# A change to a kernel

A Trainium2 kernel in Tile. Each change is traced through the code before it is run; then its result is given, and at the end why.

## The inputs

From the reference program:

~~~python
D_MODEL = 1024
BATCH = 1
SEQ = 512
DEPTH = 2
GRID_W = 64
CTX_LEN = 256
D_MIX = D_MODEL
N_MIXERS = 4
GROUP_W = D_MIX // N_MIXERS
N_PARTS = 10
D_IN = N_PARTS * GROUP_W
CONV_A_K = 31
DIFF_HEADS = 4
DIFF_DQK = GROUP_W // (2 * DIFF_HEADS)
DIFF_DV = 2 * DIFF_DQK
ROPE_HALF = DIFF_DQK // 2
ROPE_BASE = 10000.0
Q_BLOCK = 128
CHUNK = 128
SG_GROUPS = 4
SG_DIM = GROUP_W // SG_GROUPS
CONV_D_K = 3
D_FF = 4 * D_MODEL
EPS = 1e-6
kernel_name = 'hybrid_parallel_group_dit_block'
_drawn_inputs = setup_inputs
def setup_inputs(seed: int = 0) -> dict:
    key = jax.random.key(seed)
    ks = jax.random.split(key, 32)
    def nrm(k, shape, scale):
        return jax.random.normal(k, shape, jnp.float32) * scale
    def gain(k, shape):
        return 1.0 + nrm(k, shape, 0.05)
    return {
        'x': nrm(ks[0], (BATCH, SEQ, D_MODEL), 1.0),
        'c': nrm(ks[1], (BATCH, D_MODEL), 1.0),
        'ctx': nrm(ks[2], (BATCH, CTX_LEN, D_MODEL), 1.0),
        'c_ctx': nrm(ks[3], (D_MODEL,), 1.0),
        'ada_w': nrm(ks[4], (DEPTH, D_MODEL, 6 * D_MODEL), 0.5 * D_MODEL ** -0.5),
        'ada_b': nrm(ks[5], (DEPTH, 6 * D_MODEL), 0.01),
        'norm1_g': gain(ks[6], (DEPTH, D_MODEL)),
        'norm2_g': gain(ks[7], (DEPTH, D_MODEL)),
        'w_in': nrm(ks[8], (DEPTH, D_MODEL, D_IN), D_MODEL ** -0.5),
        'conv_a_w': nrm(ks[9], (DEPTH, CONV_A_K, GROUP_W), CONV_A_K ** -0.5),
        'conv_a_b': nrm(ks[10], (DEPTH, GROUP_W), 0.01),
        'ln_a_g': gain(ks[11], (DEPTH, GROUP_W)),
        'ln_a_b': nrm(ks[12], (DEPTH, GROUP_W), 0.01),
        'lam_q1': nrm(ks[13], (DEPTH, DIFF_DQK), 0.1),
        'lam_k1': nrm(ks[14], (DEPTH, DIFF_DQK), 0.1),
        'lam_q2': nrm(ks[15], (DEPTH, DIFF_DQK), 0.1),
        'lam_k2': nrm(ks[16], (DEPTH, DIFF_DQK), 0.1),
        'subln_g': gain(ks[17], (DEPTH, DIFF_DV)),
        'sg_ln_g': gain(ks[18], (DEPTH, GROUP_W)),
        'sg_ln_b': nrm(ks[19], (DEPTH, GROUP_W), 0.01),
        'sg_w': nrm(ks[20], (DEPTH, SG_GROUPS, CHUNK, CHUNK), CHUNK ** -0.5),
        'sg_b': gain(ks[21], (DEPTH, SG_GROUPS, CHUNK)),
        'conv_d_w': nrm(ks[22], (DEPTH, CONV_D_K, GROUP_W), CONV_D_K ** -0.5),
        'w_out': nrm(ks[23], (DEPTH, D_MIX, D_MODEL), D_MIX ** -0.5),
        'mlp_w1': nrm(ks[24], (DEPTH, D_MODEL, D_FF), D_MODEL ** -0.5),
        'mlp_w2': nrm(ks[25], (DEPTH, D_FF, D_MODEL), D_FF ** -0.5),
        'final_g': gain(ks[26], (D_MODEL,)),
    }
def setup_inputs(seed=0):
    import zlib
    import numpy as np
    out = dict(_drawn_inputs(seed))
    spreads = {}
    factors = {'conv_a_b': 8.0,
     'ln_a_g': 7.343,
     'ln_a_b': 64.0,
     'lam_q1': 8.0,
     'lam_k1': 27.147,
     'lam_q2': 8.0,
     'lam_k2': 8.0,
     'subln_g': 7.619,
     'sg_ln_g': 8.0,
     'sg_ln_b': 64.0,
     'sg_b': 7.574,
     'norm2_g': 3.571}
    for name, (base, spread) in spreads.items():
        noise = np.random.default_rng([zlib.crc32(name.encode()), seed]).standard_normal(out[name].shape)
        drawn = base * np.exp(spread * noise) if base else spread * noise
        out[name] = __import__('jax').numpy.asarray(drawn.astype(out[name].dtype))
    for name, factor in factors.items():
        out[name] = (out[name] * factor).astype(out[name].dtype)
    return out
~~~

## The kernel

This version passes the check below. Parts that the changes do not touch are left out, as marked.

~~~python
import heapq
import math
from contextlib import ExitStack
import concourse.bass as bass
import concourse.tile as tile
from concourse import mybir
from concourse._compat import with_exitstack
F32 = mybir.dt.float32
F32R = mybir.dt.float32r
BF16 = mybir.dt.bfloat16
AF = mybir.ActivationFunctionType
ALU = mybir.AluOpType
AX = mybir.AxisListType
PSUM = bass.MemoryType.PSUM
D = 1024
NL = 512
NC = 256
NT = NL + NC
DEPTH = 2
EPS = 1e-6
NBUF = 45
NPAD = 5
PADW = 15 + NL + 15 + NC + 15
RESERVE = 2
POOL_TAPS = 12
N_ATT = 12
ADA_GAP = (6000.0, 6000.0, 6000.0)
X_PAD = 3
N_MORE = 4
SPILL = (4, 5, 6)
SAVE_GAP = 4000.0
POOL_K = (1, 3, 5, 7)
RES_MOD = 2
SLACK = 0.0
CTX_LAG = 1
START = (0, "x", 4, 5, 1, "w", "c", 6, 7, 2, 8, 9, 3, 10, 11)
ROW0 = ("vp", "vv", "vp", "vv", "vp", "vv", "vp", "vv")
N_WT = 3
N_RAW, N_ARAW = 2, 3
S_G1, S_G2, S_CAW, S_CAB, S_LAG, S_LAB, S_CDW, S_SUB, S_ADAB = 0, 8, 16, 78, 80, 82, 84, 90, 91
N_SMALL = 91 + 48
GELU_C = 0.044715
GELU_S = math.sqrt(2.0 / math.pi)
SQ_D = 32.0 ** -0.5
K_OUT = [0, 1, 4, 5, 6, 7, 2, 3]
PRIO = {
    "weight_split": 1, "pe_main": 50, "ada_row": 45, "ada_rest": 45,
    "conv_dve": 30, "conv_pool": 30, "conv_norm": 20,
    "ev_aval": 10, "ev_agate": 10, "ev_cg": 10, "ev_xin": 10, "ev_bg": 3, "ev_u": 12, "ev_sv": 12, "ev_v": 8, "ev_qk": 8,
    "attention": 9, "attn_sub": 9, "attn_unit": 8, "attn_pv": 7, "attn_norm": 6,
    "residual": 10, "residual_ap": 14, "split_y": 2, "norm_third": 4, "norm_split": 3, "on_pool": 3, "affine": 3,
    "ev_ff": 10, "two": 14, "final_norm": 3, "group": 1, "ada_start": 2, "ada_turn": 1, "startup": 20, "cond_bcast": 7,
}
HAM_NS, HAM_COLS = 10240 / 3, 3060
class Ev:
    def __init__(self):
        self.t = None
        self.waiting = []
class Plan:
    def __init__(self):
        self.now = 0.0
        self.heap = []
        self.seq = 0
        self.prio = {}
        self.cols = {}
        self.current = 0
        self.asked = {e: [] for e in ("pe", "dve", "act", "pool")}
        self.taken = {e: False for e in self.asked}
        self.serving = {e: False for e in self.asked}
        self.taken["dma"] = False
        self.clock = {"pe": 0.0, "dve": 0.0, "act": 0.0, "pool": 0.0, "dma": 1700.0}
    def spawn(self, gen, at=None, prio=None):
        if gen not in self.prio:
            self.prio[gen] = PRIO.get(gen.__name__, self.current) if prio is None else prio
        self.seq += 1
        heapq.heappush(self.heap, (self.now if at is None else at, self.seq, gen))
    def op(self, eng, ns, lat=70.0):
        t = max(self.now, self.clock[eng]) + ns
        self.clock[eng] = t
        self.taken[eng] = False
        return t + lat
    def pe(self, cols, ns):
        w = int(max(self.now, self.clock["pe"]) / HAM_NS)
        if self.cols.get(w - 1, 0) < HAM_COLS:
            ns *= 2
        self.cols[w] = self.cols.get(w, 0) + cols
        return self.op("pe", ns, 150)
    def turn(self, eng):
        q = self.asked[eng]
        if not q and not self.taken[eng] and self.clock[eng] <= self.now:
            self.taken[eng] = True
            return
        ev = Ev()
        self.seq += 1
        heapq.heappush(q, (self.current, self.seq, ev))
        if not self.serving[eng]:
            self.serving[eng] = True
            self.spawn(self.serve(eng), prio=0)
        yield ev
    def serve(self, eng):
        while self.asked[eng]:
            if self.clock[eng] > self.now:
                yield self.clock[eng]
                continue
            if not self.taken[eng]:
                self.taken[eng] = True
                self.fire(heapq.heappop(self.asked[eng])[2])
            yield self.now
        self.serving[eng] = False
    def fire(self, ev, t=None):
        ev.t = self.now if t is None else max(t, self.now)
        for g in ev.waiting:
            self.spawn(g, ev.t)
        ev.waiting = []
    def run(self):
        while self.heap:
            t, _, g = heapq.heappop(self.heap)
            self.now = max(self.now, t)
            self.current = self.prio[g]
            try:
# ... lines 121 to 125 left out
            if isinstance(r, Ev):
                if r.t is None:
                    r.waiting.append(g)
                else:
                    self.spawn(g, max(r.t, self.now))
            else:
                self.spawn(g, max(r, self.now))
class Res:
    def __init__(self, plan, n, reserve=0, name=""):
        self.plan, self.free, self.reserve, self.name = plan, n, reserve, name
        self.queue = []
    def get(self, n=1, long=False):
        ev = Ev()
        self.queue.append((n, long, ev))
        self.serve()
        return ev
    def serve(self):
        rest = []
        for n, long, ev in self.queue:
            if self.free - n >= (self.reserve if long is True else int(long)):
                self.free -= n
                self.plan.fire(ev)
            else:
                rest.append((n, long, ev))
        self.queue = rest
    def put(self, n=1, at=None):
        def g():
            yield self.plan.now if at is None else at
            self.free += n
            self.serve()
        self.plan.spawn(g())
@with_exitstack
def hybrid_dit_kernel(
# ... lines 159 to 161 left out
    ctxT: bass.AP,
    ccol: bass.AP,
    ada0: bass.AP,
    adaT: bass.AP,
    small: bass.AP,
    fing: bass.AP,
    sgc: bass.AP,
    lamp: bass.AP,
    rope: bass.AP,
    ident: bass.AP,
    w_in: bass.AP,
    wo1: bass.AP,
# ... lines 174 to 177 left out
):
    nc = tc.nc
    P = Plan()
    const = ctx.enter_context(tc.tile_pool(name="const", bufs=1))
    ring = ctx.enter_context(tc.tile_pool(name="ring", bufs=3))
    pool = ctx.enter_context(tc.tile_pool(name="pool", bufs=NBUF))
    tiny = ctx.enter_context(tc.tile_pool(name="tiny", bufs=3))
    psp = ctx.enter_context(tc.tile_pool(name="psp", bufs=2, space=PSUM))
    ps1 = ctx.enter_context(tc.tile_pool(name="ps1", bufs=1, space=PSUM))
# ... lines 187 to 192 left out
    r_ring = Res(P, 3, name="ring")
    r_acc = Res(P, 2, name="acc")
    r_s = Res(P, 2, name="s")
    r_T = Res(P, 1, name="T")
    r_pv = Res(P, 1, name="pv")
    def buf(shape, dt=F32, name="buf"):
        return pool.tile(shape, dt, tag="u", name=name)
    def pad(name, dt=F32):
        return pool.tile([128, PADW], dt, tag="pad", bufs=NPAD, name=name)
    def bits(ap):
        return ap.bitcast(F32)
    def width(ap):
        n = 1
        for d in ap.shape[1:]:
            n *= d
        return n
    def v_tt(out, in0, in1, op):
        yield from P.turn("dve")
        nc.vector.tensor_tensor(out=out, in0=in0, in1=in1, op=op)
        return P.op("dve", 68 + 1.042 * width(out))
    def v_stt(out, in0, s, in1, op0, op1):
        yield from P.turn("dve")
        nc.vector.scalar_tensor_tensor(out=out, in0=in0, scalar=s, in1=in1, op0=op0, op1=op1)
        return P.op("dve", 130 + 1.042 * width(out))
    def v_ts(out, in0, s1, s2, op0, op1=None, psum=False):
        yield from P.turn("dve")
        if op1 is None:
            nc.vector.tensor_scalar(out=out, in0=in0, scalar1=s1, scalar2=None, op0=op0)
        else:
            nc.vector.tensor_scalar(out=out, in0=in0, scalar1=s1, scalar2=s2, op0=op0, op1=op1)
        return P.op("dve", 68 + (1.042 if psum else 0.52) * width(out))
    def v_copy(out, in_):
        yield from P.turn("dve")
        nc.vector.tensor_copy(out, in_)
        return P.op("dve", 68 + 0.52 * width(out))
    def act(out, in_, func, bias=None, scale=1.0, accum=None):
        kw = {}
        ptr = 0
        if bias is not None:
            kw["bias"] = bias
            ptr += 1
        if not isinstance(scale, float):
            ptr += 1
        if accum is not None:
            kw["accum_out"] = accum
            ptr += 1
        yield from P.turn("act")
        nc.scalar.activation(out=out, in_=in_, func=func, scale=scale, **kw)
        return P.op("act", 70 + 0.834 * width(out) + 70 * ptr)
    def a_copy(out, in_):
        yield from P.turn("act")
        nc.scalar.copy(out, in_)
        return P.op("act", (95 if width(out) > 600 else 55) + 0.834 * width(out))
    def p_tt(out, in0, in1, op):
        yield from P.turn("pool")
        nc.gpsimd.tensor_tensor(out=out, in0=in0, in1=in1, op=op)
        return P.op("pool", 100 + 2.16 * width(out) if op != ALU.pow else 300 + 165 * width(out))
    def p_ts(out, in0, s1, s2, op0, op1):
        yield from P.turn("pool")
        nc.gpsimd.tensor_scalar(out=out, in0=in0, scalar1=s1, scalar2=s2, op0=op0, op1=op1)
        return P.op("pool", 100 + 1.1 * width(out))
    def mm(out, lhsT, rhs, start, stop, ns=None):
        yield from P.turn("pe")
        nc.tensor.matmul(out, lhsT, rhs, start=start, stop=stop)
        n = width(out)
        passes = 1 if lhsT.dtype == F32R else 4
        return P.pe(n * passes, ns or max(n, 120) * passes / 2.4 + 2.5)
    def dma(out, in_, eng=None):
        (eng or nc.sync).dma_start(out=out, in_=in_)
        return P.op("dma", max(width(out) * 1.43, 60), 2300)
    id_sb = const.tile([128, 128], F32, name="id_sb")
    few = const.tile([128, 9], F32, name="few")
    ones, halves, mhalf, mean_w = few[:, 0:2], few[:, 2:4], few[:, 4:8], few[:, 8:9]
    fin_sb = const.tile([128, 8], F32, name="fin_sb")
    sc = const.tile([128, 8, 2], F32, name="sc")
    cbt = [const.tile([128, D], F32, name=f"cbt{s}") for s in range(2)]
    sm = [const.tile([128, N_SMALL], F32, name=f"sm{l}") for l in range(DEPTH)]
    md = [const.tile([128, 2, 48], F32, name=f"md{l}") for l in range(DEPTH)]
    gain1 = [const.tile([128, 2, 8], F32, name=f"gain1_{l}") for l in range(DEPTH)]
    gain2 = [const.tile([128, 2, 8], F32, name=f"gain2_{l}") for l in range(DEPTH)]
    fl = [const.tile([128, 6], F32, name=f"fl{l}") for l in range(DEPTH)]
    neglam, subg, lah = ([f[:, a:b] for f in fl] for a, b in ((0, 1), (1, 2), (2, 6)))
    caw = [sm[l][:, S_CAW:S_CAW + 62] for l in range(DEPTH)]
    X = {}
    xev = {}
    dram = ctx.enter_context(tc.tile_pool(name="dram", bufs=1, space=bass.MemoryType.DRAM))
    ysave = dram.tile([128, 8, NT], F32, name="ysave")
    xsave = dram.tile([128, 8, NL], F32, name="xsave")
    qk_dram = {(l, p): dram.tile([2, 3, 128, NT], F32, name=f"qk{l}{p}") for l in range(DEPTH) for p in range(2)}
    ev_cb = Ev()
    xp = {"n": NPAD}
    def x_get(k):
        return r_pad.get() if k >= 8 - xp["n"] else r_buf.get(1, True)
    def x_tile(k):
        return pad(f"x{k}") if k >= 8 - xp["n"] else buf([128, NT], name=f"x{k}")
    def x_put(t=None):
        r_pad.put(xp["n"], t)
        r_buf.put(8 - xp["n"], t)
        xp["n"] = X_PAD
    def cond_bcast():
        for s in range(2):
            for half in range(2):
                yield r_acc.get()
                p_ = acc_tile("acc", "cb")
                for j in range(4):
                    t = yield from mm(p_[:, j * 128:(j + 1) * 128], sc[:, half * 4 + j, s:s + 1].to_broadcast([128, 128]), id_sb,
                           True, True)
                yield t
                t = yield from a_copy(cbt[s][:, half * 512:(half + 1) * 512], p_)
                r_acc.put(1, t)
        P.fire(ev_cb, t)
    k_ev = [Ev() for _ in range(8)]
    k_left = [2] * 8
    def k_ready(k, t):
        k_left[k] -= 1
        if not k_left[k]:
            P.fire(k_ev[k], t)
    def ada_start():
        for b in range(4):
            yield r_acc.get()
            pm = acc_tile("acc", "am")
            for k in range(8):
                while not a0_q:
                    yield a0_ev[0]
                raw, t, n = a0_q[0]
                yield t
                a0_q.pop(0)
                t = yield from mm(pm[0:2, 0:256], sc[:, k, :], raw, k == 0, k == 7)
                r_att.put(n, t)
            P.spawn(ada_turn(b, pm, t))
    a0_q = []
    a0_ev = [Ev()]
    a0_done = Ev()
    def start_load(xl):
        def scale(b):
            for k in range(0, 8, 3):
                n = min(3, 8 - k)
                yield r_att.get()
                raw = buf([128, n, 256], name="a0")
                t = dma(raw, ada0[b, :, k:k + n])
                for j in range(n):
                    a0_q.append((raw[:, j], t, int(j == n - 1)))
                ev, a0_ev[0] = a0_ev[0], Ev()
                P.fire(ev)
        def shift(k):
            yield r_araw.get()
            raw = ring.tile([128, D], F32, tag="raw", bufs=N_RAW + N_ARAW, name="raw")
            P.spawn(row_start(k, raw, dma(raw, adaT[0, k])))
        for what in START:
            if what == "x":
                for k in range(8):
                    P.fire(xl[0][k], dma(X[k][:, 0:NL], xT[:, k]))
            elif what == "c":
                for k in range(8):
                    P.fire(xl[1][k], dma(X[k][:, NL:NT], ctxT[:, k]))
            elif what == "w":
                P.spawn(weight_loader())
                yield P.now + 1.0
            elif what < 4:
                yield from scale(what)
            else:
                yield from shift(what - 4)
        P.fire(a0_done)
    def row_start(k, raw, t):
        yield t
        yield ev_cb
        yield from row_work(0, k, ROW0[k], raw)
        t = yield from v_tt(md[0][:, :, k:k + 1], md[0][:, :, k:k + 1],
                            sm[0][:, S_ADAB + k:S_ADAB + k + 1].unsqueeze(1).to_broadcast([128, 2, 1]), ALU.add)
        k_ready(k, t)
    def ada_turn(b, pm, t):
        yield t
        yield r_buf.get()
        m2 = buf([2, 256], name="m2")
        t = yield from a_copy(m2, pm[0:2, 0:256])
        r_acc.put(1, t)
        yield t
        yield r_T.get()
        tp = acc_tile("T", "mt")
        for j in range(2):
            t = yield from mm(tp[:, 2 * j:2 * j + 2], m2[:, j * 128:(j + 1) * 128], id_sb[0:2, 0:2], True, True)
        r_buf.put(1, t)
        yield t
        v = tp[:, 0:4].rearrange("p (j s) -> p s j", j=2)
        r = 8 + 2 * b
        t = yield from v_tt(md[0][:, :, r:r + 2], v,
                 sm[0][:, S_ADAB + r:S_ADAB + r + 2].unsqueeze(1).to_broadcast([128, 2, 2]), ALU.add)
        r_T.put(1, t)
        t = yield from v_stt(gain1[0][:, :, 2 * b:2 * b + 2], md[0][:, :, r:r + 2], 1.0,
                  sm[0][:, S_G1 + 2 * b:S_G1 + 2 * b + 2].unsqueeze(1).to_broadcast([128, 2, 2]), ALU.add, ALU.mult)
        for j in range(2):
            k_ready(2 * b + j, t)
    nc.vector.memset(mhalf, -0.5)
    nc.scalar.activation(out=ones, in_=mhalf[:, 0:2], func=AF.Tanh)
    nc.scalar.dma_start(out=sc, in_=ccol)
    nc.scalar.dma_start(out=id_sb, in_=ident)
    for l in range(DEPTH):
        nc.scalar.dma_start(out=sm[l], in_=small[l])
    nc.scalar.dma_start(out=fin_sb, in_=fing)
    nc.vector.memset(ones, 1.0)
    nc.vector.memset(mean_w, 1.0 / 256.0)
    nc.vector.memset(halves, 0.0)
    nc.vector.memset(halves[0:64, 0:1], 1.0)
    nc.vector.memset(halves[64:128, 1:2], 1.0)
    def ada_row(l, r, engs, done):
        yield ev_cb
        yield r_araw.get()
        raw = ring.tile([128, D], F32, tag="raw", bufs=N_RAW + N_ARAW, name="raw")
        yield dma(raw, adaT[l, r])
        P.fire(done, (yield from row_work(l, r, engs, raw)))
    def row_work(l, r, engs, raw):
        yield r_buf.get()
        dump = buf([128, D], BF16, name="dump")
        t1 = P.now
        for s, e in enumerate(engs):
            if e == "v":
                yield from P.turn("dve")
                nc.vector.tensor_tensor_reduce(
                    out=dump, in0=raw, in1=cbt[s], op0=ALU.mult, op1=ALU.add, scale=1.0, scalar=0.0,
                    accum_out=md[l][:, s, r:r + 1])
                t = P.op("dve", 1140, 160)
                t1 = max(t1, t)
                yield t
            else:
                t = yield from p_tt(raw, raw, cbt[s], ALU.mult)
                yield t
                t = yield from act(raw, raw, AF.Copy, accum=md[l][:, s, r:r + 1])
                t1 = max(t1, t)
                yield t
        r_araw.put(1, t1)
        r_buf.put(1, t1)
        return t1
    def ada_fin(l, a, b, streams):
        for s in streams:
            yield from v_tt(md[l][:, s, a:b], md[l][:, s, a:b], sm[l][:, S_ADAB + a:S_ADAB + b], ALU.add)
            for p, g, dst in ((1, S_G1, gain1), (4, S_G2, gain2)):
                lo, hi = max(a, 8 * p), min(b, 8 * p + 8)
                if lo < hi:
                    yield from v_stt(dst[l][:, s, lo - 8 * p:hi - 8 * p], md[l][:, s, lo:hi], 1.0,
                          sm[l][:, g + lo - 8 * p:g + hi - 8 * p], ALU.add, ALU.mult)
        return P.clock["dve"] + 70
    def layer_consts(l, lam_sb):
        lam_init = 0.8 - 0.6 * math.exp(-0.3 * l)
        pr = lam_sb[:, DEPTH + l, 0:2]
        yield from v_tt(pr, lam_sb[:, l, 0:4:2], lam_sb[:, l, 1:4:2], ALU.mult)
        sm2 = tiny.tile([128, 2], F32, tag="lsm", bufs=1, name="lsm")
        yield from P.turn("dve")
        nc.vector.tensor_reduce(out=sm2, in_=pr, axis=AX.X, op=ALU.add)
        P.op("dve", 140)
        ex = tiny.tile([128, 2], F32, tag="lex", bufs=1, name="lex")
        yield from act(ex, sm2, AF.Exp)
        yield from v_tt(neglam[l], ex[:, 1:2], ex[:, 0:1], ALU.subtract)
        yield from v_ts(neglam[l], neglam[l], -lam_init, None, ALU.add)
        yield from v_ts(caw[l], sm[l][:, S_CAW:S_CAW + 62], 0.5, None, ALU.mult)
        yield from v_ts(lah[l], sm[l][:, S_LAG:S_LAG + 4], 0.5, None, ALU.mult)
        yield from v_ts(subg[l], sm[l][:, S_SUB:S_SUB + 1], 1.0 - lam_init, None, ALU.mult)
    order = []
    wev = []
    wt_ = {}
    def weight_loader():
        for i in range(len(order)):
            yield r_raw.get()
            raw = ring.tile([128, D], F32, tag="raw", bufs=N_RAW + N_ARAW, name="raw")
            t = dma(raw, order[i])
            P.spawn(weight_split(i, raw, t))
            while i - state["split"] > 1:
                yield state["split_ev"]
            if i == 1:
                yield a0_done
    state = {"split": -1, "split_ev": Ev()}
    split_turn = {}
    def weight_split(i, raw, t):
# ... lines 465 to 468 left out
        wh = ring.tile([128, 8, 128], F32R, tag="wh", name="wh")
        whf = wh.rearrange("p k m -> p (k m)")
        wl = ring.tile([128, 8, 128], F32R, tag="wl", name="wl")
# ... lines 472 to 481 left out
    def chunk():
        i = nxt["i"]
        nxt["i"] += 1
        return i
    def mm3(out, wh, wl, ah, al, start, stop):
        yield from mm(out, wh, ah, start, False)
        yield from mm(out, wh, al, False, False)
        return (yield from mm(out, wl, ah, False, stop))
    class Act:
        def __init__(self):
            self.hi = self.lo = self.made = None
            self.ev = [Ev(), Ev(), Ev()]
        def make(self, name):
            self.hi = buf([128, NT], F32R, name=name + "h")
            self.lo = buf([128, NT], F32R, name=name + "l")
    def thirds(t0, n):
        return range(t0 // 256, (t0 + n) // 256)
    def proj(p_, off, units, acts, t0, n):
        for k, ((wh, wl, j), a) in enumerate(zip(units, acts)):
            for s in thirds(t0, n):
                if a.ev[s].t is None or a.ev[s].t > P.now:
                    yield a.ev[s]
            t = yield from mm3(p_[:, t0 - off:t0 - off + n], wh[:, j], wl[:, j], a.hi[:, t0:t0 + n], a.lo[:, t0:t0 + n],
                    k == 0, k == len(units) - 1)
        return t
    def pair(cs, acts, spans, done):
        ps = []
        for c in cs:
            yield wev[c]
            yield r_s.get()
            ps.append(acc_tile("s", "pair"))
        for t0, n in spans:
            ts = [0.0, 0.0]
# ... lines 515 to 526 left out
    def units_of(i):
        wh, wl = wt_[i]
        return [(wh, wl, j) for j in range(8)]
    def acc_tile(kind, name="acc"):
        if kind == "s":
            return psp.tile([128, 1024], F32, tag="s", name=name)
        if kind == "acc":
            return psp.tile([128, 512], F32, tag="acc", name=name)
        return ps1.tile([128, 512], F32, tag=kind, name=name)
    r_ps = {"s": r_s, "acc": r_acc, "T": r_T, "pv": r_pv}
    def token_rstd(st, nb, scale):
        v = tiny.tile([128, 4], F32, tag="rs", name="rs")
        t = yield from v_ts(v[:, 0:nb], st, scale, EPS, ALU.mult, ALU.add, True)
        yield t
        r = tiny.tile([128, 4], F32, tag="rr", name="rr")
        t = yield from p_tt(r[:, 0:nb], v[:, 0:nb], mhalf[:, 0:nb], ALU.pow)
        yield t
        return r
    def rms_bcast(a, n, scale, kind):
        nb = n // 128
        yield r_T.get()
        st = acc_tile("T", "st")
        for b in range(nb):
            t = yield from mm(st[:, b:b + 1], a[:, b * 128:(b + 1) * 128], ones[:, 0:1], True, True)
        yield t
        r = yield from token_rstd(st[:, 0:nb], nb, scale)
        r_T.put(1)
        yield r_ps[kind].get()
        rb = acc_tile(kind, "rb")
        for b in range(nb):
            t = yield from mm(rb[:, b * 128:(b + 1) * 128], r[:, b:b + 1].to_broadcast([128, 128]), id_sb, True, True)
        yield t
        return rb
    def sum_squares(src, evs, n, eng):
        a = None
        for k, ev in enumerate(evs):
            yield ev
            yield r_buf.get()
            sq = buf([128, n], name="sq")
            t = yield from act(sq, src(k), AF.Square)
            yield t
            if a is None:
                a = sq
            else:
                t = yield from (v_tt if eng == "v" else p_tt)(a, a, sq, ALU.add)
                r_buf.put(1, t)
        yield t
        return a
    def norm_tiles(h, ss, t0, n, s, gain, shift, mod_ev, kind, pool_k=()):
# ... lines 576 to 581 left out
        def tile_done(t):
            left[0] -= 1
            if not left[0]:
                r_buf.put(1, t)
        def make(k):
            if h[k].made is None:
                h[k].made = Ev()
                yield r_buf.get(2, 12)
                h[k].make("h")
                P.fire(h[k].made)
            yield h[k].made
        def on_dve():
            for k in range(8):
                if k not in pool_k:
                    yield mod_ev[k]
                    yield from make(k)
                    yield r_buf.get()
                    u = buf([128, n], name="nu")
                    t = yield from v_stt(u, X[k][:, t0:t0 + n], gain[:, s, k:k + 1], a, ALU.mult, ALU.mult)
                    tile_done(t)
                    P.spawn(norm_split(h[k], u, t0, n, shift[:, s, k:k + 1], t))
                    yield t
        def on_pool():
            for k in pool_k:
                yield mod_ev[k]
                yield from make(k)
                yield r_buf.get()
                u = buf([128, n], name="nu")
                t = yield from p_tt(u, X[k][:, t0:t0 + n], a, ALU.mult)
                tile_done(t)
                P.spawn(affine(k, u, t))
                yield t
        def affine(k, u, t):
            yield t
            t = yield from act(u, u, AF.Identity, bias=shift[:, s, k:k + 1], scale=gain[:, s, k:k + 1])
            yield t
            yield from split(h[k], t0, n, u)
            r_buf.put(1)
        if pool_k:
            P.spawn(on_pool())
        yield from on_dve()
    def norm_split(hk, u, t0, n, sh, t):
        yield t
        t = yield from act(hk.hi[:, t0:t0 + n], u, AF.Identity, bias=sh)
        yield t
        t = yield from v_stt(hk.lo[:, t0:t0 + n], u, sh, bits(hk.hi[:, t0:t0 + n]), ALU.add, ALU.subtract)
        r_buf.put(1, t)
        for q in thirds(t0, n):
            P.fire(hk.ev[q], t)
    def split(a, t0, n, src):
        t = yield from a_copy(a.hi[:, t0:t0 + n], src)
        yield t
        t = yield from v_tt(a.lo[:, t0:t0 + n], src, bits(a.hi[:, t0:t0 + n]), ALU.subtract)
        for q in thirds(t0, n):
            P.fire(a.ev[q], t)
        yield t
    def gelu2(z, n):
        yield r_buf.get()
        sq = buf([128, n], name="gsq")
        t = yield from act(sq, z, AF.Square)
        yield t
        t = yield from v_stt(sq, sq, 1.0 / GELU_C, z, ALU.add, ALU.mult)
        yield t
        t = yield from act(sq, sq, AF.Tanh, scale=GELU_S * GELU_C)
        yield t
        t = yield from v_stt(z, sq, 1.0, z, ALU.add, ALU.mult)
        r_buf.put(1, t)
        yield t
    W_ORDER = [("cm", 0, 0), ("cm", 1, 0), ("cm", 0, 1), ("cm", 1, 1), ("tm", 6, 0), ("cm", 5, 0), ("cm", 5, 1),
               ("tm", 4, 0), ("cm", 2, 0), ("cm", 3, 0), ("cm", 8, 0), ("cm", 9, 0), ("cm", 7, 0),
               ("cm", 8, 1), ("cm", 9, 1), ("cm", 2, 1), ("cm", 3, 1), ("cm", 7, 1)]
    for l in range(DEPTH):
        for kind, part, hf in W_ORDER:
            order.append(w_in[l, part * 2 + hf])
# ... lines 656 to 666 left out
    wev.extend(Ev() for _ in order)
    def free_ring(i):
        wt_.pop(i)
        r_ring.put(1, P.clock["pe"])
    class Layer:
        pass
    def mixers(L):
# ... lines 674 to 696 left out
        alc = {(p, hf): Ev() for p in range(10) for hf in range(2)}
        def ev_aval(hf, p_, t0, n, put=r_acc.put):
            t = yield from a_copy(z[0, hf][:, t0:t0 + n], p_[:, 0:n])
            put(1, t)
            yield t
        def ev_agate(hf, p_, t0, n, put=r_acc.put):
            if t0 == 0:
                yield r_pad.get()
# ... lines 705 to 732 left out
        def conv_dve(hf):
# ... lines 734 to 737 left out
            for j in range(31 - POOL_TAPS):
                w_ = caw[l][:, hf * 31 + j:hf * 31 + j + 1]
                if j == 0:
                    t = yield from v_ts(ca[:, 0:wd], gp[:, 0:wd], w_, sm[l][:, S_CAB + hf:S_CAB + hf + 1], ALU.mult, ALU.add)
                else:
                    t = yield from v_stt(ca[:, 0:wd], gp[:, j:j + wd], w_, ca[:, 0:wd], ALU.mult, ALU.add)
# ... lines 744 to 773 left out
        def conv_norm():
# ... lines 775 to 780 left out
            for t0, n, o in src:
                yield r_pv.get()
                mp = acc_tile("pv", "mean")
                for i in range(2):
                    t = yield from mm(mp[:, 0:n], mean_w.to_broadcast([128, 128]), L.cy[i][:, o:o + n], i == 0, i == 1)
                yield t
                for i in range(2):
# ... lines 788 to 862 left out
        def stacks(pair):
            src = [qk_dram[l, pair][i].bitcast(F32R) for i in range(2)]
            for hs in range(4):
                yield r_buf.get(2)
                st = [buf([96, NT], F32R, name=nm) for nm in ("qs", "ks")]
                for i, w in enumerate((full, NT)):
                    yield from P.turn("pool")
                    nc.gpsimd.dma_start(out=st[i][:, 0:w], in_=src[i][:, 32 * hs:32 * hs + 32, 0:w])
                    t = P.op("pool", 1030, 2900)
                L.stk[pair][hs] = st
                if hs % 2:
                    P.fire(L.stk_ev[pair, hs // 2], t)
        def ev_v(bp, blks, p_):
            if bp == 0:
                yield r_buf.get(2, True)
                L.v = [buf([128, 3, 256], name=f"v{i}") for i in range(2)]
            for i in range(2):
                b = blks[bp + i]
                t = yield from a_copy(L.v[b // 3][:, b % 3], p_[:, i * 256:(i + 1) * 256])
                P.fire(L.v_ev[b], t)
            r_acc.put(1, t)
            yield t
        r_e = Res(P, 3, name="e")
        r_wt = Res(P, N_WT, name="wt")
        def attn_sub(pair, hh, sub, qt, k0, kn, e, su, done):
# ... lines 888 to 895 left out
            mx = tiny.tile([128, 2], F32, tag="mx", name="mx")
# ... lines 897 to 904 left out
        def attn_unit(pair, hh, qt, k0, kn, wt, qi, done):
# ... lines 906 to 908 left out
            su = tiny.tile([128, 4], F32, tag="su", bufs=5, name="su")
# ... lines 910 to 976 left out
        def more_units():
            yield L.w_done
            yield r_buf.get(N_MORE, True)
            r_att.put(N_MORE)
            r_e.put(N_MORE // 2)
            P.fire(L.more_ev)
        def stack_free(done):
            for ev in done:
                yield ev
            r_buf.put(8)
# ... lines 987 to 1036 left out
        def ev_cg(hf, p_, t0, n):
            t = yield from a_copy(z[8, hf][:, t0:t0 + n], p_[:, 0:n])
            r_acc.put(1, t)
            yield t
        def ev_xin(hf, p_, t0, n):
            dx, dc = z[8, hf], L.yf[6 + hf]
            t1 = t0 + n
            t = yield from v_tt(dx[:, t0:t1], p_[:, 0:n], dx[:, t0:t1], ALU.mult)
            r_acc.put(1, t)
            yield t
            w_ = [sm[l][:, S_CDW + hf * 3 + j:S_CDW + hf * 3 + j + 1] for j in range(3)]
            yield from v_ts(dc[:, t0:t1], dx[:, t0:t1], w_[1], None, ALU.mult)
            t = yield from v_stt(dc[:, t0 + 1:t1], dx[:, t0:t1 - 1], w_[0], dc[:, t0 + 1:t1], ALU.mult, ALU.add)
# ... lines 1050 to 1055 left out
        def ev_bg(hf, p_, t0, n):
            yield z["d_ev", hf]
            u = L.yf[6 + hf][:, t0:t0 + n]
            t = yield from v_tt(u, p_[:, 0:n], u, ALU.mult)
            r_acc.put(1, t)
            if t0 + n == full:
                P.fire(L.yf_ev[6 + hf], t)
        def sg_load():
            yield r_buf.get(2, True)
            L.sg = [buf([128, 512], name="sgln"), buf([128, 768], name="sgw")]
            dma(L.sg[0], sgc[l, :, 0:512])
            L.sg_t = dma(L.sg[1], sgc[l, :, 512:1280])
            yield r_buf.get(2, True)
            L.sv = [buf([128, 3, 256], name=f"sv{i}") for i in range(2)]
        def ev_sv(bp, blks, p_):
            yield r_buf.get()
            zc = buf([128, 512], name="zsv")
            t = yield from a_copy(zc, p_[:, 0:512])
            r_acc.put(1, t)
            yield t
            yield from gelu2(zc, 512)
            st = tiny.tile([128, 2, 6], F32, tag="bst", name="bst")
            mv = tiny.tile([128, 2, 2], F32, tag="bmv", name="bmv")
            for i in range(2):
                yield from P.turn("dve")
                nc.vector.bn_stats(out=st[:, i], in_=zc[:, i * 256:(i + 1) * 256])
                P.op("dve", 335)
                yield from P.turn("dve")
                nc.vector.bn_aggr(out=mv[:, i], in_=st[:, i])
                t = P.op("dve", 80)
            yield t
            r = yield from token_rstd(mv[:, :, 1], 2, 0.25)
            t = yield from v_ts(r[:, 0:2], r[:, 0:2], 0.5, None, ALU.mult)
            yield max(t, L.sg_t)
            for i in range(2):
                b = blks[bp + i]
# ... lines 1092 to 1098 left out
        def ev_u(hf, p_, t0, n):
            zu = L.yf[4 + hf][:, t0:t0 + n]
            t = yield from a_copy(zu, p_[:, 0:n])
            r_acc.put(1, t)
            yield t
            yield from gelu2(zu, n)
# ... lines 1105 to 1107 left out
            yield r_s.get()
            sp = acc_tile("s", "sp")
            for b in bs:
                for gi in range(2):
                    g = hf * 2 + gi
                    t = yield from mm(sp[gi * 64:(gi + 1) * 64, b * 128 - t0:(b + 1) * 128 - t0],
                           L.sv[b // 3][:, b % 3, g * 64:(g + 1) * 64], L.sg[1][:, g * 128:(g + 1) * 128], True, True)
            yield t
# ... lines 1116 to 1130 left out
        def before(part, hf):
            if part == 0:
                yield r_buf.get(1, True)
                z[0, hf] = buf([128, NT], name="aval")
            elif part == 8:
                yield r_buf.get(1, True)
                z[8, hf] = buf([128, NT], name="cg")
            elif part == 9:
                yield r_buf.get(1, True)
                L.yf[6 + hf] = buf([128, NT], name="yd")
                z["d_ev", hf] = Ev()
            elif part == 5:
                yield r_buf.get(1, True)
                L.yf[4 + hf] = buf([128, NT], name="yu")
        def first_two():
            cs = [chunk(), chunk()]
            ps = []
            for part in range(2):
                yield from before(part, 0)
                yield r_s.get()
                ps.append(acc_tile("s", "w"))
            for c in cs:
                yield wev[c]
# ... lines 1154 to 1178 left out
        for kind, part, hf in steps:
# ... lines 1180 to 1182 left out
            if kind == "tm":
# ... lines 1184 to 1190 left out
                for bp in range(0, len(blks), 2):
                    yield r_acc.get()
                    p_ = acc_tile("acc", "tm")
                    for i in range(2):
                        b = blks[bp + i]
                        for k in range(8):
# ... lines 1197 to 1203 left out
                            o_ = p_[:, i * 256:(i + 1) * 256]
                            yield from mm(o_, ah, wh, k == 0, False)
                            yield from mm(o_, ah, wl, False, False)
                            t = yield from mm(o_, al, wh, False, k == 7)
                    P.spawn((ev_v if part == 4 else ev_sv)(bp, blks, p_), t)
                for c in ci:
# ... lines 1210 to 1216 left out
            for t0, n in ([(0, NL), (NL, NC)] if part == 3 else segs):
                yield r_acc.get()
                p_ = acc_tile("acc", "w")
                t = yield from proj(p_, t0, units_of(c), h, t0, n)
                fn = {0: ev_aval, 1: ev_agate, 8: ev_cg, 9: ev_xin, 7: ev_bg, 5: ev_u}.get(part)
# ... lines 1222 to 1225 left out
    def split_y(L, k):
# ... lines 1227 to 1229 left out
        if k in SPILL:
            t = dma(ysave[:, k, 0:full], L.yf[k][:, 0:full])
            r_buf.put(1, t)
            yield t
# ... lines 1234 to 1237 left out
            raw = buf([128, full], name="yr")
            yield dma(raw, ysave[:, k, 0:full])
            yield from split(a, 0, full, raw)
            r_buf.put(1)
        elif k < 2:
            yield r_pad.get()
            a.hi = pad("yh", F32R)
# ... lines 1245 to 1254 left out
    def residual(L, p_, off, m, t0, n, part, kind, ev=None):
        s = 1 if t0 >= NL else 0
        yield xev[m]
        yield L.gate_ev[part]
        t = yield from v_stt(X[m][:, t0:t0 + n], p_[:, t0 - off:t0 - off + n], md[L.l][:, s, part * 8 + m:part * 8 + m + 1],
                  X[m][:, t0:t0 + n], ALU.mult, ALU.add)
        if kind:
            r_ps[kind].put(1, t)
        if ev is not None:
            P.fire(ev, t)
        yield t
    def residual_ap(L, p_, off, m, t0, n, part):
        s = 1 if t0 >= NL else 0
        yield L.gate_ev[part]
        yield r_buf.get()
        d = buf([128, n], name="res")
        t = yield from act(d, p_[:, t0 - off:t0 - off + n], AF.Copy, scale=md[L.l][:, s, part * 8 + m:part * 8 + m + 1])
        r_acc.put(1, t)
        yield t
        yield xev[m]
        t = yield from p_tt(X[m][:, t0:t0 + n], X[m][:, t0:t0 + n], d, ALU.add)
        r_buf.put(1, t)
        yield t
    def reload_x(L):
        last = L.last
        for k in range(8):
            if k == 8 - X_PAD:
                for i in range(2):
                    yield L.y[i].ev[0]
            yield x_get(k)
            X[k] = x_tile(k)
            t = dma(X[k][:, 0:NL], xsave[:, k] if last else xT[:, k])
            if not last:
                t = dma(X[k][:, NL:NT], ctxT[:, k])
            P.fire(xev[k], t)
    def save_x(L):
        for a in L.h:
            for ev in a.ev:
                yield ev
        pads = xp["n"]
        xp["n"] = X_PAD
        for k in range(8):
            t = dma(xsave[:, k], X[k][:, 0:NL])
            (r_pad if k >= 8 - pads else r_buf).put(1, t)
            yield P.now + SAVE_GAP
    def out_proj(L):
# ... lines 1301 to 1305 left out
        for m in range(8):
# ... lines 1307 to 1317 left out
            for t0, n in L.segs:
                yield r_acc.get()
                p_ = acc_tile("acc", "wo")
                t = yield from proj(p_, t0, us, [L.y[k] for k in K_OUT[0:6]], t0, n)
                if m % RES_MOD:
                    P.spawn(residual_ap(L, p_, t0, m, t0, n, 2), t)
                else:
                    P.spawn(residual(L, p_, t0, m, t0, n, 2, "acc"), t)
            for c in held:
                free_ring(c)
# ... lines 1328 to 1333 left out
        for s in range(2 if L.last else 3):
# ... lines 1335 to 1337 left out
            for m in range(8):
                yield r_s.get()
                p_ = acc_tile("s", "wo")
                wh, wl = wt_[cs[m // 4]]
                us = [(wh, wl, (m % 4) * 2 + j) for j in range(2)]
# ... lines 1343 to 1347 left out
    def norm_third(L, h, xe, s, gain, shift, mod_ev):
        ss = sum_squares(lambda k: X[k][:, 256 * s:256 * s + 256], [xe[k, s] for k in range(8)], 256, "p")
        yield from norm_tiles(h, ss, 256 * s, 256, 1 if s == 2 else 0, gain, shift, [mod_ev] * 8, "acc", POOL_K)
    def ev_ff(L, f, p_, off, t0, n, kind):
        yield r_buf.get()
        rl = buf([128, n], name="rl")
# ... lines 1354 to 1364 left out
    def mlp(L, nxt_layer):
# ... lines 1366 to 1368 left out
        for g in range(4):
            ff = [Act() for _ in range(8)]
            i = 0
            while i < 8:
                if g == 0 and i == 0:
# ... lines 1374 to 1376 left out
                    yield from pair([chunk(), chunk()], L.h2, [(256 * s, 256) for s in range(ns)],
                                    lambda j, p_, t0, n, kind: ev_ff(L, ff[j], p_, 0, t0, n, kind))
                    i = 2
                    continue
# ... lines 1381 to 1384 left out
                yield r_s.get()
                p_ = acc_tile("s", "w1")
                for t0, n in L.segs:
                    t = yield from proj(p_, 0, units_of(c), L.h2, t0, n)
                P.spawn(ev_ff(L, ff[i], p_, 0, 0, full, "s"), t)
                free_ring(c)
                i += 1
            if g == 3:
                r_buf.put(16, P.clock["pe"])
                L.x3 = {(m, s): Ev() for m in range(8) for s in range(3)}
                for s in range(ns):
# ... lines 1396 to 1399 left out
                    else:
                        P.spawn(final_norm(L, s))
            m = 0
            while m < 8:
                if g == 3 and m == 6:
                    cs = [chunk(), chunk()]
                    for s in range(ns):
                        for j, c in enumerate(cs):
                            if s == 0:
                                yield wev[c]
                            yield r_s.get()
                            p_ = acc_tile("s", "w2")
                            t = yield from proj(p_, 256 * s, units_of(c), ff, 256 * s, 256)
                            P.spawn(residual(L, p_, 256 * s, 6 + j, 256 * s, 256, 5, "s", L.x3[6 + j, s]), t)
                            if s == ns - 1:
                                free_ring(c)
                    break
                c = chunk()
                yield wev[c]
                yield r_s.get()
                p_ = acc_tile("s", "w2")
                for t0, n in L.segs:
                    t = yield from proj(p_, 0, units_of(c), ff, t0, n)
                def two(p_=p_, m=m, g=g):
                    for i, (t0, n) in enumerate(L.segs):
                        lastseg = i == len(L.segs) - 1
                        yield from residual(L, p_, 0, m, t0, n, 5, "s" if lastseg else None)
                        if g == 3:
                            for q in thirds(t0, n):
                                P.fire(L.x3[m, q])
                P.spawn(two(), t)
                free_ring(c)
                m += 1
            r_buf.put(16, P.clock["pe"])
    def final_norm(L, s):
        ss = sum_squares(lambda k: X[k][:, 256 * s:256 * s + 256], [L.x3[k, s] for k in range(8)], 256, "p")
        a = yield from ss
        rb = yield from rms_bcast(a, 256, 1.0 / D, "acc")
        r_buf.put(1)
        for k in range(8):
            yield r_buf.get()
            o_ = buf([128, 256], name="fo")
            t = yield from v_stt(o_, X[k][:, 256 * s:256 * s + 256], fin_sb[:, k:k + 1], rb[:, 0:256], ALU.mult, ALU.mult)
            yield t
            nc.sync.dma_start(out=outT[:, k, 256 * s:256 * s + 256], in_=o_)
            t = P.op("dma", 400, 2000)
            r_buf.put(1, t)
    layers = []
    for l in range(DEPTH):
        L = Layer()
        L.l, L.last = l, l == DEPTH - 1
        L.mod1_ev, L.mod2_ev = Ev(), Ev()
        L.gate_ev = {2: Ev(), 5: Ev()}
        L.h = [Act() for _ in range(8)]
        L.h2 = [Act() for _ in range(8)]
        layers.append(L)
    def startup():
        L = layers[0]
        yield r_buf.get(8 - NPAD + 16)
        yield r_pad.get(NPAD)
        for a in L.h:
            a.make("h")
            a.made = Ev()
            P.fire(a.made)
        xl = [[Ev() for _ in range(8)] for _ in range(2)]
        th = tiny.tile([128, 8, 2], F32, tag="cth", bufs=1, name="cth")
        yield from act(th, sc, AF.Tanh, scale=0.5)
        yield from v_ts(th, th, 0.5, 0.5, ALU.mult, ALU.add)
        t = yield from v_tt(sc, sc, th, ALU.mult)
        for k in range(8):
            X[k] = x_tile(k)
        P.spawn(start_load(xl))
        P.spawn(cond_bcast())
        yield t
        P.spawn(ada_start())
        yield 6000.0
        def group(t0, n, s):
            ss = sum_squares(lambda k: X[k][:, t0:t0 + n], xl[s], n, "v")
            yield from norm_tiles(L.h, ss, t0, n, s, gain1[0], md[0][:, :, 0:8], k_ev, "pv")
            done[s] = True
            if len(done) == 2:
                x_put()
        done = {}
        P.spawn(group(0, NL, 0))
        P.spawn(group(NL, NC, 1))
        yield r_buf.get()
        lam_sb = buf([128, 2 * DEPTH, 4, 32], name="lam")
        yield dma(lam_sb[:, 0:DEPTH], lamp)
        for l in range(DEPTH):
            yield from layer_consts(l, lam_sb)
        r_buf.put(1, P.clock["dve"])
    def ada_rest():
        L0, L1 = layers
        yield L0.h[7].ev[0]
        def rows(l, parts, engs, gap, streams):
            ds = []
            for part in parts:
                for k in range(8):
                    d = Ev()
                    ds.append(d)
                    P.spawn(ada_row(l, part * 8 + k, engs, d))
                    yield P.now + gap
            for d in ds:
                yield d
        yield from rows(0, (2,), "vp", ADA_GAP[0], (0, 1))
        t = yield from ada_fin(0, 16, 24, (0, 1))
        P.fire(L0.gate_ev[2], t)
        yield from rows(0, (3, 4), "vp", ADA_GAP[1], (0, 1))
        t = yield from ada_fin(0, 24, 40, (0, 1))
        P.fire(L0.mod2_ev, t)
        yield from rows(0, (5,), "vp", ADA_GAP[2], (0, 1))
        t = yield from ada_fin(0, 40, 48, (0, 1))
        P.fire(L0.gate_ev[5], t)
        yield L0.h2[0].ev[2]
        yield from rows(1, (0, 1), "vv", 9000.0, (0, 1))
        t = yield from ada_fin(1, 0, 16, (0, 1))
        P.fire(L1.mod1_ev, t)
        yield from rows(1, (2, 3, 4, 5), "v", 6000.0, (0,))
        t = yield from ada_fin(1, 16, 48, (0,))
        P.fire(L1.mod2_ev, t)
        for part in (2, 5):
            P.fire(L1.gate_ev[part], t)
    finished = []
    def pe_main():
        for i, L in enumerate(layers):
            yield from mixers(L)
            yield from out_proj(L)
            yield from mlp(L, layers[i + 1] if i + 1 < DEPTH else None)
        finished.append(1)
    L0 = layers[0]
    P.spawn(startup())
    P.spawn(pe_main(), 1.0)
    P.spawn(ada_rest(), 1.0)
    P.run()
    assert finished, (nxt, [(r.name, r.free, [(q[0], q[1]) for q in r.queue]) for r in
                            (r_buf, r_raw, r_ring, r_acc, r_s, r_T, r_pv)])
def _host(inputs):
    import numpy as np
    f = lambda n: np.asarray(inputs[n])
    L = DEPTH
# ... lines 1540 to 1542 left out
    out["ctxT"] = f("ctx")[0].T.reshape(8, 128, NC).transpose(1, 0, 2)
    out["ccol"] = np.stack([f("c")[0], f("c_ctx")]).reshape(2, 8, 128).transpose(2, 1, 0)
    a0 = f("ada_w")[0, :, D:2 * D].reshape(8, 128, 4, 256).transpose(2, 1, 0, 3)
    out["ada0"] = np.ascontiguousarray(a0)
    out["adaT"] = f("ada_w").transpose(0, 2, 1).reshape(L, 48, 128, D)
    sub = np.concatenate([f("subln_g"), f("subln_g")], axis=1)[:, :, None]
    taps = lambda a, n: a.transpose(0, 2, 1).reshape(L, 2, 128, n).transpose(0, 2, 1, 3).reshape(L, 128, 2 * n)
    out["small"] = np.concatenate(
        [col(f("norm1_g")), col(f("norm2_g")), taps(f("conv_a_w"), 31), col(f("conv_a_b")), col(f("ln_a_g")),
         col(f("ln_a_b")), taps(f("conv_d_w"), 3), sub, col(f("ada_b"))], axis=2)
    out["fing"] = f("final_g").reshape(8, 128).T
    bc = lambda a: np.broadcast_to(a[:, None, :], (L, 128, a.shape[-1]))
    sgw = f("sg_w").transpose(0, 3, 1, 2).reshape(L, 128, 512)
# ... lines 1556 to 1567 left out
    out["rope"] = np.stack([np.cos(ang), sign * np.sin(ang)], axis=1).astype(np.float32)
    out["ident"] = np.eye(128, dtype=np.float32)
    wi = f("w_in").reshape(L, 8, 128, 10, 2, 128).transpose(0, 3, 4, 2, 1, 5).reshape(L, 10, 2, 128, D)
    wt = f("w_in").reshape(L, 2, 4, 128, 10, 256).transpose(0, 4, 1, 3, 2, 5).reshape(L, 10, 2, 128, D)
# ... lines 1572 to 1579 left out
def kernel(**inputs):
# ... lines 1581 to 1586 left out
    for name, a in arrays.items():
        args[name] = nc.dram_tensor(name, a.shape, mybir.dt.from_np(a.dtype), kind="ExternalInput").ap()
    args["outT"] = nc.dram_tensor("outT", (128, 8, NL), F32, kind="ExternalOutput").ap()
# ... lines 1590 to 1595 left out
~~~

## The check

Each version is built for the chip and then run in the instruction-level simulator with its race detector on. The run must end, and the outputs must be finite and agree with the reference within bounds. A version can fail by a data race, a semaphore race, a deadlock, NaN or inf, wrong values, a read of memory that it has not written, or a refusal by the build. The simulator fills memory that was never written with NaN and refuses most reads of bytes that still belong to an earlier tile. Tile gives a tile its slot at its first write; tiles of one tag take their slots in the order in which the code first writes them, while other ready work may be reordered; a deadlock over slots is found when the kernel is built.

## Change 1, to the kernel above

~~~diff
--- before.py
+++ after.py
@@ -33,8 +33,9 @@
 RES_MOD = 2
 SLACK = 0.0
 CTX_LAG = 1
-START = (0, "x", 4, 5, 1, "w", "c", 6, 7, 2, 8, 9, 3, 10, 11)
-ROW0 = ("vp", "vv", "vp", "vv", "vp", "vv", "vp", "vv")
+WARM = 3
+START = (0, "p", "x", 4, 5, 1, "w", "c", 6, 7, 2, 8, 9, 3, 10, 11, "q")
+ROW0 = ("vp", "pp") * 4
 N_WT = 3
 N_RAW, N_ARAW = 2, 3
 S_G1, S_G2, S_CAW, S_CAB, S_LAG, S_LAB, S_CDW, S_SUB, S_ADAB = 0, 8, 16, 78, 80, 82, 84, 90, 91
@@ -49,7 +50,7 @@
     "ev_aval": 10, "ev_agate": 10, "ev_cg": 10, "ev_xin": 10, "ev_bg": 3, "ev_u": 12, "ev_sv": 12, "ev_v": 8, "ev_qk": 8,
     "attention": 9, "attn_sub": 9, "attn_unit": 8, "attn_pv": 7, "attn_norm": 6,
     "residual": 10, "residual_ap": 14, "split_y": 2, "norm_third": 4, "norm_split": 3, "on_pool": 3, "affine": 3,
-    "ev_ff": 10, "two": 14, "final_norm": 3, "group": 1, "ada_start": 2, "ada_turn": 1, "startup": 20, "cond_bcast": 7,
+    "ev_ff": 10, "two": 14, "final_norm": 3, "group": 1, "ada_start": 2, "ada_turn": 1, "startup": 20, "cond_bcast": 7, "row_start": 5, "on_dve": 4,
 }
 HAM_NS, HAM_COLS = 10240 / 3, 3060
 class Ev:
@@ -339,7 +340,12 @@
             raw = ring.tile([128, D], F32, tag="raw", bufs=N_RAW + N_ARAW, name="raw")
             P.spawn(row_start(k, raw, dma(raw, adaT[0, k])))
         for what in START:
-            if what == "x":
+            if what == "p":
+                dma(sm[0], small[0])
+            elif what == "q":
+                dma(sm[1], small[1])
+                dma(fin_sb, fing)
+            elif what == "x":
                 for k in range(8):
                     P.fire(xl[0][k], dma(X[k][:, 0:NL], xT[:, k]))
             elif what == "c":
@@ -384,11 +390,9 @@
             k_ready(2 * b + j, t)
     nc.vector.memset(mhalf, -0.5)
     nc.scalar.activation(out=ones, in_=mhalf[:, 0:2], func=AF.Tanh)
-    nc.scalar.dma_start(out=sc, in_=ccol)
-    nc.scalar.dma_start(out=id_sb, in_=ident)
-    for l in range(DEPTH):
-        nc.scalar.dma_start(out=sm[l], in_=small[l])
-    nc.scalar.dma_start(out=fin_sb, in_=fing)
+    sc_t = dma(sc, ccol)
+    id_t = dma(id_sb, ident)
+    nc.vector.memset(cbt[0][:, 0:512], 0.0)
     nc.vector.memset(ones, 1.0)
     nc.vector.memset(mean_w, 1.0 / 256.0)
     nc.vector.memset(halves, 0.0)
@@ -1455,23 +1459,26 @@
         layers.append(L)
     def startup():
         L = layers[0]
+        xl = [[Ev() for _ in range(8)] for _ in range(2)]
         yield r_buf.get(8 - NPAD + 16)
         yield r_pad.get(NPAD)
+        for k in range(8):
+            X[k] = x_tile(k)
+        P.spawn(start_load(xl))
         for a in L.h:
             a.make("h")
             a.made = Ev()
             P.fire(a.made)
-        xl = [[Ev() for _ in range(8)] for _ in range(2)]
+        for i in range(WARM):
+            yield r_acc.get()
+            r_acc.put(1, (yield from mm(acc_tile("acc", "warm"), cbt[0][:, 0:128], cbt[0][:, 0:512], True, True)))
+        yield sc_t
         th = tiny.tile([128, 8, 2], F32, tag="cth", bufs=1, name="cth")
         yield from act(th, sc, AF.Tanh, scale=0.5)
         yield from v_ts(th, th, 0.5, 0.5, ALU.mult, ALU.add)
         t = yield from v_tt(sc, sc, th, ALU.mult)
-        for k in range(8):
-            X[k] = x_tile(k)
-        P.spawn(start_load(xl))
-        P.spawn(cond_bcast())
-        yield t
-        P.spawn(ada_start())
+        P.spawn(ada_start(), t)
+        P.spawn(cond_bcast(), max(t, id_t))
         yield 6000.0
         def group(t0, n, s):
             ss = sum_squares(lambda k: X[k][:, t0:t0 + n], xl[s], n, "v")
~~~

### Trace

1. The diff, hunk by hunk.
 - Constants: `WARM = 3`; `START` gains "p" after the first scale block and "q" at the very end; `ROW0` goes from "vp","vv" alternating to "vp","pp" alternating.
 - `PRIO`: entries for `row_start` and `on_dve`, which steer plan order only.
 - `start_load`: "p" loads `sm[0]`; "q" loads `sm[1]` and `fin_sb`.
 - Preamble: the scalar-queue DMAs of `sc`, `id_sb`, `sm[0]`, `sm[1]`, `fin_sb` go away. `sc` and `id_sb` return through `dma` on sync. `cbt[0][:, 0:512]` is zeroed.
 - `startup`: X tiles and `start_load` come before the `h` tiles; three warm matmuls into tag "acc"; `ada_start` and `cond_bcast` are spawned at stated times.

2. Warm matmuls. Each one reads `cbt[0][:, 0:128]` and `cbt[0][:, 0:512]`, F32, all written by the new VectorE memset. The output is [128, 512] F32, 2 KiB, one PSUM bank, with start set. The tile is never read, and the next "acc" user takes the slot under Tile's own dependency. `cond_bcast` later overwrites `cbt[0]` through `a_copy`, which Tile orders after the matmul reads. This closes.

3. `sc` and `id_sb`. Both DMAs are traced in the preamble, ahead of `startup`. The Tanh reads `sc` after that in trace order, and `cond_bcast` and `ada_turn` read `id_sb` after it too. Tile supplies the waits whatever the planned times are. This closes.

4. Tile order. X now takes its tiles and first writes before `h`; `h` is `buf` tag "u" with the same count, 16 + 3, taken by `yield r_buf.get(8 - NPAD + 16)`. The a0 tiles draw on `r_att` (its definition is left out; `r_att.get()` gates each). The number of tiles alive is not raised by the reorder.

5. `sm[0]`. Are there readers before "p"? `start_load` starts at plan time about 0. `scale(0)` makes three `r_att.get()` calls out of what `N_ATT = 12` suggests are 12 places, so "p" is traced at once. All come later. This closes.

6. `sm[1]`. Its sole writer is now "q", behind all eight shifts. Its first reader is `layer_consts(1, ...)` in `startup`: `v_ts(caw[l], sm[l][:, S_CAW:S_CAW + 62], 0.5, ...)`, then `lah[1]` and `subg[1]`. Nothing in `startup` waits for "q" or `a0_done`. Which is traced first?
 - The plan's DMA clock begins at 1700. `sc` adds 60 and `id_sb` 183: 1943. Scale 0 adds 1098 + 1098 + 732: about 4870. "p" adds 199: 5070. The eight x loads add 5857: 10930. Shifts 4 and 5 (rows 0 and 1) add 1464 each: 13860. Scale 1: 16790. "w" traces two weight loads: 19715. "c": 22640. Shift 6 (row 2): 24110.
 - All of that is traced at plan time near 0, as `dma` does not yield. Shift 7 is the fourth `r_araw.get()`. The `r_araw` line is left out, but `N_ARAW = 3` and `bufs=N_RAW + N_ARAW` give three places, so it blocks until row 0 is released.
 - `startup` reaches 6000, spawns the groups and issues the `lamp` DMA: 256 × 1.43 = 366, so the clock is 24475, and the event is at about 26.8 us.

7. When can "q" be traced? Eight shifts with three places need five releases.
 - Row 0 arrives at about 14.7 us; "vp" costs about 1.1 + 2.3 + 1.0 us, so release is near 19.3.
 - Row 3 is then issued behind the `lamp` DMA: clock about 25.9, arrival about 28.2. It is "pp": two rounds of 2312 ns on Pool and about 1 us on ScalarE, so no release before about 34.8.
 - Row 1 arrives at 16.2 and, being "pp", is released near 25. Row 4 is issued then, behind scale 2's 2.9 us, and arrives past 32.
 - Row 2 arrives near 26.4 and is released near 31. The fourth and fifth releases must come from rows 3, 4 or 5, so "q" is not traced before about 35 us.

8. Could `startup` be held past 35 us? `layer_consts` does not yield on completion times, only on turns; ahead of `caw[1]` stand about ten short VectorE ops and two ScalarE ops. Priority 20 is low, so busy VectorE work could delay it. Between 27 and 35 us that work is mainly: the context group's adds (about 335 ns each), two row reductions, and the norms of the two groups, which are gated by `k_ev[k]` and hence by the same slow rows. VectorE has plenty of idle turns, so `layer_consts(1)` is traced near 28 to 30 us, several microseconds ahead of "q".

9. Consequence. Tile orders accesses by trace order, so the `v_ts` on `caw[1]` has no earlier writer of `sm[1]` to wait for, and the later DMA becomes a write after that read. The `v_ts` reads 62 columns never written, as do `lah[1]` and `subg[1]`. Even after "q" lands, `lah[1]` and `subg[1]` stay derived from NaN, and `caw[1]` loses its factor of 0.5.

10. "pp" in `row_work`. `p_tt(raw, raw, cbt[s], ALU.mult)` is in place. With "vp" the VectorE pass writes `dump` and leaves `raw` intact for the one Pool pass. With "pp", s = 0 leaves raw·cbt[0] in `raw`, and `act(raw, raw, AF.Copy, ...)` keeps it; s = 1 multiplies that by `cbt[1]`. So `md[0][:, 1, k]` for k = 1, 3, 5, 7 is a sum of w·c·c_ctx instead of w·c_ctx. The context's shift in layer 0 is wrong on half its channel blocks, on every schedule: finite but wrong. It would show only at the final comparison.

11. `fin_sb`: read in `final_norm` of the last layer, long after "q". This closes.

12. Weighing. Two faults stand. The in-place "pp" product is certain and gives wrong values at the end. The unwritten `sm[1]` read rests on plan times with a margin of about five microseconds, and is met far earlier, during startup. The forecast is a read of never-written memory at the layer-1 constants; if the plan happened to trace "q" first, the failure would be wrong values.

Verdict before the run: it reads memory that it has not written, or goes out of bounds (chance of passing: 2 in 100).

### Result

The version read memory that it had not written, or went out of bounds.

~~~text
RuntimeError: Attempt to read data for sbuf tensor sm1_82 (id: 13) accessed memory that's uninitialized
~~~

## Trying a fix

Steps 6 to 9 found it: `sm1_82` is `sm[1]`, read by `layer_consts(1, ...)` before "q" is traced. The constants must wait for `a0_done`, keeping the late load. Step 10's "pp" fault also needs mending: its first product needs scratch that leaves `raw` intact.

~~~diff
--- before.py
+++ after.py
@@ -407,5 +407,5 @@
     def row_work(l, r, engs, raw):
         yield r_buf.get()
-        dump = buf([128, D], BF16, name="dump")
+        dump = buf([128, D], BF16, name="dump") if "v" in engs else buf([128, 514], name="dump")
         t1 = P.now
         for s, e in enumerate(engs):
@@ -416,4 +416,14 @@
                     accum_out=md[l][:, s, r:r + 1])
                 t = P.op("dve", 1140, 160)
+                t1 = max(t1, t)
+                yield t
+            elif s + 1 < len(engs):
+                for i in range(2):
+                    c0, c1 = 512 * i, 512 * i + 512
+                    t = yield from p_tt(dump[:, 0:512], raw[:, c0:c1], cbt[s][:, c0:c1], ALU.mult)
+                    yield t
+                    t = yield from act(dump[:, 0:512], dump[:, 0:512], AF.Copy, accum=dump[:, 512 + i:513 + i])
+                    yield t
+                t = yield from v_tt(md[l][:, s, r:r + 1], dump[:, 512:513], dump[:, 513:514], ALU.add)
                 t1 = max(t1, t)
                 yield t
@@ -1494,4 +1504,6 @@
         yield dma(lam_sb[:, 0:DEPTH], lamp)
         for l in range(DEPTH):
+            if l:
+                yield a0_done
             yield from layer_consts(l, lam_sb)
         r_buf.put(1, P.clock["dve"])
~~~

`a0_done` fires only after "q" is traced, so the constants read loaded data. For "pp", two half products go to `dump` and their sums are added; only the last product overwrites `raw`. At 514 F32 columns, `dump` is 2056 bytes, under the 3072 of an `NT` tile, so no slot grows. The new risk is `lam` holding one buffer longer: no shift waits for `startup`, so a cycle is unlikely. A changed plan could still expose an ordering fault in left-out lines. Chance of passing: 83 in 100.

The patched version passed the check.

The pass confirms that both fixes together meet the check, in the simulator and not on a chip; neither was run alone. The wait cures the unwritten read, and the scratch leaves `raw` for the second product. "The constants must wait for `a0_done`" is too strong: an event of its own, fired right after "q" is traced, would order them and keep the late load; "q" could also stand earlier in `START`. Given up: earlier layer-1 constants, one buffer held longer, and extra Pool, ScalarE and VectorE operations.

## Why change 1 failed

The rule comes from the code and Tile's dependency tracking: a read is ordered only behind writes traced before it. The original kernel traced the `small` loads in the preamble, ahead of every reader. A chip would be harmed too (not run): `lah[1]` and `subg[1]` would come from stale SBUF, and the late DMA would overwrite the halved `caw[1]`. The in-place "pp" product is a second, separate fault.

The trace in hindsight. Steps 6 to 9 decided it: "q" as the only load, no wait in `startup`, and the release count.

Step 1 is false in part: "entries for `row_start` and `on_dve`, which steer plan order only". `on_dve` is never spawned, being run by `yield from on_dve()`, so its entry does nothing. Step 6's "Its sole writer is now "q"" is too strong: `caw[1]` is a slice of `sm[1]`, so the first `v_ts` writes that tile too, though only after reading it; "q" is the only load.

Steps 5 to 7 rested on left-out `r_att` and `r_araw` lines, and step 8's "plenty of idle turns" on estimated plan times. The result settles that `sm[1]` was read before its load; it does not show the estimated 28 to 30 us. Step 10's wrong product holds by the code; the patched version mends it, but no run shows it alone.

To carry over. When a constant's load moves from the preamble into a loader that blocks on buffer releases, find every reader and check that it is traced after that load. An event fired once the load is traced makes this so whatever the plan's times are; a fixed delay makes it so only while those times allow, as for `sm[0]` here.
